# A change to a kernel

A Trainium2 kernel in raw Bass. Each change is traced through the code before it is run; then its result is given, and at the end why.

## The inputs

From the reference program:

~~~python
D_MODEL = 1024
BATCH = 1
SEQ = 512
DEPTH = 2
ALPHA = (2 * DEPTH) ** 0.25
BETA = (8 * DEPTH) ** -0.25
LN_EPS = 1e-5
A_HEADS = 8
A_HEAD_DIM = 64
IDX_HEADS = 8
IDX_DIM = 64
TOPK_MAX = 256
Q_BLOCK = 128
G_HEADS = 4
G_DK = 128
G_DV = 128
G_RANK = 16
G_TAU = 16.0
G_CHUNK = 64
M_INNER = 2 * D_MODEL
M_HEADS = 4
M_DH = M_INNER // M_HEADS
M_CONV = 4
M_QKV_BLOCK = 4
M_CHUNK = 64
D_FF = 4 * D_MODEL
A_WIDTH = A_HEADS * A_HEAD_DIM
G_WIDTH = G_HEADS * G_DV
EVEN_SPLITS = (A_HEADS * A_HEAD_DIM, A_HEAD_DIM, A_HEAD_DIM,
               IDX_HEADS * IDX_DIM, IDX_DIM, IDX_HEADS,
               G_HEADS * G_DK, G_HEADS * G_DK, G_HEADS * G_DV, G_HEADS * G_DV, G_RANK)
EVEN_COLS = sum(EVEN_SPLITS)
kernel_name = "hybrid_dsa_gla_mlstm_deepnorm"
_drawn_inputs = setup_inputs
def setup_inputs(seed: int = 0) -> dict:
    key = jax.random.key(seed)
    ks = iter(jax.random.split(key, 32))
    def nrm(shape, scale):
        return jax.random.normal(next(ks), shape, jnp.float32) * scale
    NE = (DEPTH + 1) // 2
    NO = DEPTH // 2
    nblk = M_INNER // M_QKV_BLOCK
    f_bias = jnp.linspace(3.0, 6.0, M_HEADS, dtype=jnp.float32)[None, :] + nrm((NO, M_HEADS), 0.01)
    i_bias = nrm((NO, M_HEADS), 0.1)
    return {
        "x": nrm((BATCH, SEQ, D_MODEL), 1.0),
        "ev_w_in": nrm((NE, D_MODEL, EVEN_COLS), D_MODEL ** -0.5),
        "ev_g_w2": nrm((NE, G_RANK, G_HEADS * G_DK), G_RANK ** -0.5),
        "ev_g_b2": nrm((NE, G_HEADS * G_DK), 0.1),
        "ev_g_norm": 1.0 + nrm((NE, G_HEADS, G_DV), 0.02),
        "ev_w_out": nrm((NE, A_WIDTH + G_WIDTH, D_MODEL), (A_WIDTH + G_WIDTH) ** -0.5 * BETA),
        "od_w_in": nrm((NO, D_MODEL, 2 * M_INNER), D_MODEL ** -0.5),
        "od_conv_w": nrm((NO, M_CONV, M_INNER), M_CONV ** -0.5),
        "od_conv_b": nrm((NO, M_INNER), 0.02),
        "od_w_q": nrm((NO, nblk, M_QKV_BLOCK, M_QKV_BLOCK), M_QKV_BLOCK ** -0.5),
        "od_w_k": nrm((NO, nblk, M_QKV_BLOCK, M_QKV_BLOCK), M_QKV_BLOCK ** -0.5),
        "od_w_v": nrm((NO, nblk, M_QKV_BLOCK, M_QKV_BLOCK), M_QKV_BLOCK ** -0.5),
        "od_w_gate": nrm((NO, 3 * M_INNER, 2 * M_HEADS), (3 * M_INNER) ** -0.5),
        "od_b_gate": jnp.concatenate([i_bias, f_bias], axis=-1),
        "od_skip": 1.0 + nrm((NO, M_INNER), 0.02),
        "od_norm": 1.0 + nrm((NO, M_HEADS, M_DH), 0.02),
        "od_w_out": nrm((NO, M_INNER, D_MODEL), M_INNER ** -0.5 * BETA),
        "ln1_g": 1.0 + nrm((DEPTH, D_MODEL), 0.02),
        "ln1_b": nrm((DEPTH, D_MODEL), 0.02),
        "ln2_g": 1.0 + nrm((DEPTH, D_MODEL), 0.02),
        "ln2_b": nrm((DEPTH, D_MODEL), 0.02),
        "mlp_w1": nrm((DEPTH, D_MODEL, D_FF), D_MODEL ** -0.5),
        "mlp_w2": nrm((DEPTH, D_FF, D_MODEL), D_FF ** -0.5 * BETA),
    }
def setup_inputs(seed=0):
    import zlib
    import numpy as np
    out = dict(_drawn_inputs(seed))
    spreads = {}
    factors = {'ev_g_w2': 3.042,
     'ev_g_b2': 7.019,
     'ev_g_norm': 8.0,
     'od_conv_b': 4.598,
     'od_skip': 8.0,
     'od_norm': 8.0}
    for name, (base, spread) in spreads.items():
        noise = np.random.default_rng([zlib.crc32(name.encode()), seed]).standard_normal(out[name].shape)
        drawn = base * np.exp(spread * noise) if base else spread * noise
        out[name] = __import__('jax').numpy.asarray(drawn.astype(out[name].dtype))
    for name, factor in factors.items():
        out[name] = (out[name] * factor).astype(out[name].dtype)
    return out
~~~

## The kernel

This version passes the check below. Parts that the changes do not touch are left out, as marked.

~~~python
from contextlib import ExitStack
import concourse.bass as bass
from concourse import mybir
F32 = mybir.dt.float32
F32R = mybir.dt.float32r
U32 = mybir.dt.uint32
ALU = mybir.AluOpType
ACT = mybir.ActivationFunctionType
AX = mybir.AxisListType
P = 128
SLOTS = 8
WIDE = 512
# ... lines 13 to 15 left out
A_HEADS, A_DIM, TOPK = 8, 64, 128
G_HEADS, G_DIM, G_RANK, G_TAU = 4, 128, 16, 16.0
M_HEADS, M_CONV, M_BLK = 4, 4, 4
def hybrid_trunk(nc, x, ev_w_in, ev_g_w2, ev_g_b2, ev_g_norm, ev_w_out, od_w_in, od_conv_w, od_conv_b,
                 od_w_q, od_w_k, od_w_v, od_w_gate, od_b_gate, od_skip, od_norm, od_w_out,
                 ln1_g, ln1_b, ln2_g, ln2_b, mlp_w1, mlp_w2, out):
    _, S, D = x.shape
    T = S // P
    KD = D // P
    DEPTH = ln1_g.shape[0]
    ALPHA = (2 * DEPTH) ** 0.25
    FF = mlp_w1.shape[2]
    CH = FF // WIDE
    INNER = od_w_out.shape[1]
    DH = INNER // M_HEADS
    CT = DH // P
# ... lines 32 to 46 left out
    LAPS = [column_lap(w_in, IQ, 512), small_lap, column_lap(w_in, AQ, 512), column_lap(w_in, GQ, 512),
            column_lap(w_in, GK, 512), column_lap(w_in, GV, 512), column_lap(w_in, GR, 512),
            column_lap(ev_w_out[0], 0, WIDE), column_lap(ev_w_out[0], WIDE, WIDE)]
    L_IQ, L_SMALL, L_AQ, L_GQ, L_GK, L_GV, L_GR, L_WO = range(8)
    WIDTHS = {L_SMALL: 232}
    def add_mlp(layer):
        base = len(LAPS)
# ... lines 54 to 59 left out
    L_MLP0 = add_mlp(0)
    L_XM = len(LAPS)
    for h in range(M_HEADS):
        LAPS.append(column_lap(od_w_in[0], h * WIDE, WIDE))
    L_GATE, L_PROJ = {}, {}
# ... lines 65 to 71 left out
    L_MLP1 = add_mlp(1)
    N_LAPS = len(LAPS)
    top = ExitStack()
    def sem(name):
        return top.enter_context(nc.semaphore(name))
    def sbuf(scope, name, shape, dt=F32):
        return scope.enter_context(nc.sbuf_tensor(name, shape, dt))
    with top:
        resid = sbuf(top, "resid", [P, T, D])
        xT_hi = sbuf(top, "xT_hi", [P, KD, S], F32R)
        xT_lo = sbuf(top, "xT_lo", [P, KD, S], F32R)
        w_raw = sbuf(top, "w_raw", [P, SLOTS, WIDE])
        w_hi = sbuf(top, "w_hi", [P, SLOTS, WIDE], F32R)
        w_lo = sbuf(top, "w_lo", [P, SLOTS, WIDE], F32R)
        ident = sbuf(top, "ident", [P, P])
        eps = sbuf(top, "eps", [P, 1])
        ones = sbuf(top, "ones", [P, P])
        ps = top.enter_context(nc.psum_tensor("ps", [P, 8, WIDE], F32))
        w_landed = [sem(f"w_landed{k}") for k in range(SLOTS)]
        w_rounded = sem("w_rounded")
        w_split = sem("w_split")
        w_used = sem("w_used")
        xp_done = sem("xp_done")
        xp_hi = sem("xp_hi")
        xp_lo = sem("xp_lo")
        added = sem("added")
        consts = sem("consts")
        dve_step = sem("dve_step")
        act_step = sem("act_step")
        pool_step = sem("pool_step")
        n_step = {"dve": 0, "act": 0, "pool": 0}
        n_added = [0]
        n_xp = [0]
        def stepper(eng, name, semaphore):
            def step(ins):
                n_step[name] += 1
                ins.then_inc(semaphore, 1)
                eng.wait_ge(semaphore, n_step[name])
            return step
        def load_tile(sp, lap, k, parts):
            if not (isinstance(lap, int) and lap == 0):
                sp.wait_ge(w_split, lap * SLOTS + k - SLOTS + 1)
            for col, src in parts:
                sp.dma_start(w_raw[:, k, col:col + src.shape[1]], src).then_inc(w_landed[k], 16)
        def load_lap(sp, lap):
            if lap < N_LAPS:
                for k in range(SLOTS):
                    load_tile(sp, lap, k, LAPS[lap](k))
        def landed(lap):
            before = not isinstance(lap, int) or lap >= L_SMALL
            return (lap + 1 + (len(small_lap(0)) - 1 if before else 0)) * 16
        def round_tile(act, lap, k, width=WIDE):
            act.wait_ge(w_landed[k], landed(lap))
            if not (isinstance(lap, int) and lap == 0):
                act.wait_ge(w_used, lap * SLOTS + k - SLOTS + 1)
            act.activation(w_hi[:, k, 0:width], w_raw[:, k, 0:width], ACT.Copy).then_inc(w_rounded, 1)
        def split_tile(dve, lap, k, width=WIDE):
# ... lines 129 to 137 stand in the diff
                for k in ks:
                    split_tile(dve, lap, k, WIDTHS.get(lap, WIDE) if isinstance(lap, int) else WIDE)
        def tile_T(pe, k, a_hi, a_lo, outs, first, last):
            for dst, c0, cn in outs:
                pe.matmul(dst, w_hi[:, k, c0:c0 + cn], a_hi, start=first, stop=False)
                pe.matmul(dst, w_hi[:, k, c0:c0 + cn], a_lo, start=False, stop=False)
                mm = pe.matmul(dst, w_lo[:, k, c0:c0 + cn], a_hi, start=False, stop=last)
            mm.then_inc(w_used, 1)
        def tile_N(pe, k, a_hi, a_lo, bank0, first, last):
            for t in range(T):
                ts = slice(t * P, (t + 1) * P)
                pe.matmul(ps[:, bank0 + t, :], a_hi[:, ts], w_hi[:, k, :], start=first, stop=False)
                pe.matmul(ps[:, bank0 + t, :], a_hi[:, ts], w_lo[:, k, :], start=False, stop=False)
                mm = pe.matmul(ps[:, bank0 + t, :], a_lo[:, ts], w_hi[:, k, :], start=False, stop=last)
# ... lines 152 to 156 left out
        def lap_N(pe, lap, bank0):
            for k in range(SLOTS):
                pe.wait_ge(w_split, lap * SLOTS + k + 1)
                tile_N(pe, k, xT_hi[:, k, :], xT_lo[:, k, :], bank0, k == 0, k == SLOTS - 1)
        def lap_rows(pe, lap, a_hi, a_lo, bank_left, bank_right, before_left, before_right):
            for half, bank0, before in ((0, bank_left, before_left), (1, bank_right, before_right)):
                before()
# ... lines 164 to 169 stand in the diff
            return (lap + 1) * SLOTS
        def add_half(dve, half, bank0):
            for t in range(T):
                r = resid[:, t, half * WIDE:(half + 1) * WIDE]
                dve.tensor_tensor(r, ps[:, bank0 + t, :], r, ALU.add).then_inc(added, 1)
        def transpose_pe(pe, src, t):
# ... lines 176 to 196 stand in the diff
        g_w2_all = sbuf(even, "g_w2", [64 + G_RANK, WIDE])
        g_w2 = g_w2_all[64:64 + G_RANK, :]
        g_b2 = sbuf(even, "g_b2", [65, WIDE])[64:65, :]
        x_landed, params = sem("x_landed"), sem("params")
        with nc.Block() as block:
            @block.sync
            def _(sp):
                for t in range(T):
                    sp.dma_start(resid[:, t, :], x[0, t * P:(t + 1) * P, :]).then_inc(x_landed, 16)
                load_lap(sp, 0)
                load_lap(sp, 1)
# ... lines 208 to 231 left out
            def _(pe):
                pe.wait_ge(consts, 1)
                pe.wait_ge(x_landed, 16 * T)
                for t in range(T):
                    transpose_pe(pe, resid, t)
            @block.scalar
            def _(act):
                act.dma_start(g_w2, ev_g_w2[0]).then_inc(params, 16)
                act.dma_start(g_b2, ev_g_b2[0:1, :]).then_inc(params, 16)
                for t in range(T):
                    transpose_act(act, 0, t)
                    act.mul(resid[:, t, :], resid[:, t, :], ALPHA)
                round_lap(act, 0)
            @block.vector
            def _(dve):
                for t in range(T):
                    transpose_dve(dve, 0, t)
                split_lap(dve, 0)
        n_xp[0] = 8
        gla_in = ExitStack()
# ... lines 252 to 280 left out
            def _(sp):
                for lap in range(L_IQ + 2, L_GR + 3):
                    load_lap(sp, lap)
# ... lines 284 to 389 left out
            def _(pool):
                step = stepper(pool, "pool", pool_step)
                def causal(ap, fill):
                    return pool.affine_select(out=ap, in_=ap, compare_op=ALU.is_ge, fill=fill, base=0,
                                              pattern=[[-1, P]], channel_multiplier=1)
                step(pool.memset(key_mask[:, 0, 0:P], 0.0))
                causal(key_mask[:, 0, 0:P], MASKED).then_inc(mask_ready, 1)
                for b in range(1, T):
                    pool.wait_ge(score_added, b * A_HEADS)
                    causal(score[:, b - 1, b * P:(b + 1) * P], NEG).then_inc(causal_done, 1)
                for b in range(1, T):
                    pool.wait_ge(chosen, b)
                    causal(key_mask[:, b, b * P:(b + 1) * P], MASKED).then_inc(mask_ready, 1)
# ... lines 403 to 520 left out
        with nc.Block() as block:
            @block.sync
            def _(sp):
                sp.dma_start(g_norm[:], ev_g_norm[0:1].rearrange("o h d -> o (h d)").broadcast_to([P, WIDE])
                             ).then_inc(g_norm_landed, 16)
# ... lines 526 to 638 left out
            def _(dve):
# ... lines 640 to 689 left out
                for c in range(T):
# ... lines 691 to 695 left out
                    for h in range(G_HEADS):
                        ins = dve.bn_aggr(g_mv[:, h, :], g_stat[:, h, :])
# ... lines 698 to 701 left out
                    for h in range(G_HEADS):
                        hs = slice(h * P, (h + 1) * P)
                        ins = dve.tensor_scalar(diff[:, 0, hs], ps[:, 4 + c, hs], g_mv[:, h, 0:1],
                                                g_std[:, c % 2, h:h + 1], ALU.subtract, ALU.mult)
                    step(ins)
                    dve.wait_ge(sg_ready, c + 1)
# ... lines 708 to 716 stand in the diff
            def _(pe):
                for t in range(T):
# ... lines 719 to 731 stand in the diff
                    transpose_dve(dve, base, t)
# ... lines 733 to 821 stand in the diff
            h_lo = sbuf(own, f"h_lo{m}", [P, 2, 4, S], F32R)
            HB = m * CH * 4
            AB = n_added[0]
            up = lambda c: L0 + 2 * c - 1
            down = lambda c: L0 + 2 * c + 2
            last = CH - 1
            DOWN_LAST = L0 + 2 * CH - 1
            assert CH % 2 == 0
# ... lines 830 to 835 stand in the diff
                        for k in range(SLOTS):
# ... lines 837 to 842 stand in the diff
                        for k in range(SLOTS):
                            pe.wait_ge(w_split, lap * SLOTS + k + 1)
                            tile_T(pe, k, xT_hi[:, k, :], xT_lo[:, k, :], full_banks(bank0), k == 0, k == SLOTS - 1)
                    def down_chunk(c, lap, par, bank_left, left_free, right_free):
                        pe.wait_ge(h_ready, HB + c * 4 + 4)
                        lap_rows(pe, lap, lambda kk: h_hi[:, par, kk, :], lambda kk: h_lo[:, par, kk, :],
                                 bank_left, 4 - bank_left, left_free, right_free)
                    def both(c, par, first=False):
# ... lines 851 to 853 left out
                        down_chunk(c, down(c), par, 4 * par,
                                   (lambda: None) if first else (lambda: pe.wait_ge(added, AB + c * 8)),
                                   lambda: pe.wait_ge(h_relu, HB + c * 4 + 8))
                    pe.wait_ge(xp_lo, n_xp[0])
                    up_chunk(0, L0, 0)
                    both(0, 0, first=True)
# ... lines 860 to 867 stand in the diff
                        act.wait_ge(w_used, lap * SLOTS + SLOTS)
                        act.wait_ge(h_ready, HB + c * 4) if not isinstance(c, int) or HB + c else None
                        for j in range(4):
                            act.activation(r_buf[:, j, :], ps[:, bank0 + j, :], ACT.Relu).then_inc(h_relu, 1)
                        if deep:
                            act.wait_ge(w_used, (lap - 1) * SLOTS)
                        for j in range(4):
                            act.wait_ge(h_relu, HB + c * 4 + j + 1)
                            act.activation(h_hi[:, par, j, :], r_buf[:, j, :], ACT.Square).then_inc(h_rounded, 1)
                    def both(c, par):
# ... lines 878 to 890 stand in the diff
                        for j in range(4):
                            dve.wait_ge(h_rounded, HB + c * 4 + j + 1)
                            dve.tensor_tensor(r_buf[:, j, :], r_buf[:, j, :], r_buf[:, j, :], ALU.mult).then_inc(h_sq, 1)
                        for j in range(4):
                            dve.wait_ge(h_sq, HB + c * 4 + j + 1)
                            dve.tensor_tensor(h_lo[:, par, j, :], r_buf[:, j, :], h_hi[:, par, j, :].bitcast(F32),
                                              ALU.subtract).then_inc(h_ready, 1)
                    def add_down(half, lap, bank0):
                        dve.wait_ge(w_used, lap * SLOTS + 4 + 4 * half)
                        add_half(dve, half, bank0)
                    def both(c, par):
                        split_lap(dve, down(c))
                        rest(c + 1, 1 - par)
                        split_lap(dve, up(c + 2), range(4))
# ... lines 905 to 926 stand in the diff
        val = sbuf(odd, "val", [P, T, INNER])
        qk_blk = sbuf(odd, "qk_blk", [P, NC, M_BLK])
        bd_mask = sbuf(odd, "bd_mask", [P, P // M_BLK, M_BLK])
# ... lines 930 to 951 left out
        PAD = M_CONV - 1
        N_PARAMS = 28
        with nc.Block() as block:
            @block.sync
            def _(sp):
# ... lines 957 to 970 left out
                for d in range(M_BLK):
                    for i in range(3):
                        param(g_rows[d:P:M_BLK, i, :, :], od_w_gate[0, i * INNER:(i + 1) * INNER].rearrange(
                            "(t j e) g -> j t (e g)", t=NC, e=M_BLK))
                    param(k_rows[d:P:M_BLK, :, :], od_w_k[0].rearrange("(t j) d e -> j t (d e)", t=NC))
                assert n_params[0] == N_PARAMS
                for lap in range(L_XM + 2, L_GATE[0] + 2):
                    load_lap(sp, lap)
            @block.gpsimd
            def _(pool):
                step = stepper(pool, "pool", pool_step)
                pool.memset(xm[:, :, :, 0:PAD], 0.0).then_inc(od_zero, 1)
# ... lines 983 to 996 left out
            def _(pe):
# ... lines 998 to 1025 left out
                pe.wait_ge(xm_out, CT * M_HEADS)
                from_group(M_HEADS - 1)
            @block.scalar
            def _(act):
# ... lines 1030 to 1035 stand in the diff
                    if g == 0:
                        act.wait_ge(od_zero, 2)
                        act.wait_ge(od_params, 16 * N_PARAMS)
# ... lines 1039 to 1043 left out
                    for j in range(CT):
# ... lines 1045 to 1047 left out
                        act.activation(conv[:, ct % 2, :], ps[:, j, :], ACT.Identity, bias=conv_b[:, ct:ct + 1],
                                       scale=conv_w[:, PAD, ct:ct + 1]).then_inc(conv0, 1)
# ... lines 1050 to 1055 left out
            def _(dve):
# ... lines 1057 to 1063 left out
                for i in range(3):
# ... lines 1065 to 1067 left out
                    if i == 1:
                        step(dve.tensor_tensor(g_fold[:, 0, :, :], g_fold[:, 0, :, :], g_fold[:, 1, :, :], ALU.add))
                dve.tensor_copy(g_mat[:, :, :, 0:4], g_fold[:, :, :, 0:4]).then_inc(fold_done, 1)
                dve.tensor_copy(g_mat[:, :, :, 32:36], g_fold[:, :, :, 4:8]).then_inc(fold_done, 1)
                def values_out(g):
# ... lines 1073 to 1078 stand in the diff
                        ct = g * CT + j
                        dve.wait_ge(conv0, ct + 1)
                        for tap in range(PAD):
                            ins = dve.scalar_tensor_tensor(out=conv[:, ct % 2, :], in0=xm[:, g % 2, j, tap:tap + S],
# ... lines 1083 to 1098 left out
        b_row = sbuf(rows, "b_row", [4, S])
# ... lines 1100 to 1105 left out
        sig_ready = sem("sig_ready")
        with nc.Block() as block:
            @block.sync
            def _(sp):
                load_lap(sp, L_GATE[0] + 2)
            @block.gpsimd
            def _(pool):
                step = stepper(pool, "pool", pool_step)
                pool.memset(one_row[:], 1.0).then_inc(row_const, 1)
                step(pool.memset(above[:], 0.0))
                step(pool.affine_select(out=above[:], in_=above[:], compare_op=ALU.is_ge, fill=MASKED, base=0,
                                        pattern=[[1, P]], channel_multiplier=-1))
            @block.scalar
            def _(act):
                step = stepper(act, "act", act_step)
                act.activation(i_row[:], gate_x[0:4, :], ACT.Identity, bias=gate_b[0:4, :])
                step(act.activation(f_rows[32:36, 0, :], gate_x[32:36, :], ACT.Identity, bias=gate_b[32:36, :]))
                step(act.activation(f_rows[32:36, 1, :], f_rows[32:36, 0, :], ACT.Abs))
                step(act.activation(f_rows[32:36, 1, :], f_rows[32:36, 1, :], ACT.Exp, scale=-1.0))
                act.activation(f_rows[32:36, 1, :], f_rows[32:36, 1, :], ACT.Ln, bias=1.0).then_inc(f_ready, 1)
                act.wait_ge(m_done, 1)
                act.activation(m_row[:], m_row[:], ACT.Exp, scale=-1.0).then_inc(em_ready, 1)
                round_lap(act, L_GATE[0] + 1)
                act.wait_ge(w_used, lap_done(L_GATE[0]))
                for t in range(T):
                    act.activation(hg[:, t, :], ps[:, 4 + t, :], ACT.Sigmoid).then_inc(sig_ready, 1)
# ... lines 1132 to 1148 left out
            def _(pe):
                lap_N(pe, L_GATE[0], 4)
                pe.wait_ge(a_ready, 1)
                for t in range(T):
                    pe.transpose(ps[:, 0, t * 4:t * 4 + 4], a_row[:, t * P:(t + 1) * P], ident[0:4, 0:4])
                pe.wait_ge(em_ready, 1)
                for t in range(T):
                    mm = pe.transpose(ps[:, 0, (T + t) * 4:(T + t) * 4 + 4], m_row[:, t * P:(t + 1) * P],
                                      ident[0:4, 0:4])
                mm.then_inc(cols_done, 1)
        rows.close()
        heads = ExitStack()
# ... lines 1161 to 1168 left out
        y_hi = sbuf(heads, "y_hi", [P, CT, S], F32R)
        y_lo = sbuf(heads, "y_lo", [P, CT, S], F32R)
# ... lines 1171 to 1173 left out
        den_mm, den_ready, num_mm, h_gated, h_var, h_stdr, h_normed = (
            sem("den_mm"), sem("den_ready"), sem("num_mm"), sem("h_gated"), sem("h_var"), sem("h_stdr"),
            sem("h_normed"))
        hT_mm, xs_ready, y_f32, y_rounded, y_ready = (sem("hT_mm"), sem("xs_ready"), sem("y_f32"), sem("y_rounded"),
                                                      sem("y_ready"))
        AB = n_added[0]
# ... lines 1180 to 1189 stand in the diff
                for h in range(M_HEADS):
                    for j in range(CT):
                        if h >= 1:
                            pool.wait_ge(z_mm, CT * (h - 1) + j + 1)
                        pool.tensor_tensor(
# ... lines 1195 to 1200 stand in the diff
                    pe.matmul(ps[:, far(h) + 3, :], ident[0:M_HEADS, h:h + 1].broadcast_to([M_HEADS, P]), neg_M[:], start=True, stop=True).then_inc(m_bc, 1)
                    for j in range(CT):
                        pe.wait_ge(bdqk_ready, h * CT + j + 1)
# ... lines 1204 to 1207 left out
                def dots(h):
                    pe.wait_ge(z_out, CT * (h + 1))
                    for i in range(T):
                        n = (T - i) * P
                        for j in range(CT):
                            mm = pe.matmul(ps[:, far(h) + i, 0:n], xcT[:, h * CT + j, i * P:(i + 1) * P],
# ... lines 1214 to 1217 left out
                def numerators(h):
# ... lines 1219 to 1223 left out
                    for t in range(T):
                        for i in range(t + 1):
                            mm = pe.matmul(ps[:, near(h) + t, :], lhs(i, t), val[:, i, h * DH:(h + 1) * DH],
                                           start=(i == 0), stop=(i == t))
                        mm.then_inc(num_mm, 1)
                def turn(h):
                    pe.wait_ge(h_normed, T * (h + 1))
                    for j in range(CT):
                        if h < LAST:
                            pe.wait_ge(z_out, CT * (h + 1) + j + 1)
                        for t in range(T):
                            mm = pe.transpose(ps[:, near(h) + j, t * P:(t + 1) * P], hg[:, t, j * P:(j + 1) * P],
                                              ident[:])
# ... lines 1237 to 1248 stand in the diff
                            pe.wait_ge(w_split, L_PROJ[h] * SLOTS + half * 4 + kk + 1)
                            tile_N(pe, half * 4 + kk, y_hi[:, kk, :], y_lo[:, kk, :], bank0, kk == 0, kk == 3)
                start(0)
                dots(0)
                for h in range(M_HEADS):
                    numerators(h)
                    if h < LAST:
                        pe.wait_ge(den_ready, h + 1)
                        lap_N(pe, L_GATE[h + 1], far(h))
# ... lines 1258 to 1268 stand in the diff
                    act.wait_ge(m_bc, h + 1)
                    act.activation(neg_all[:], ps[:, far(h) + 3, :], ACT.Copy).then_inc(m_bc_out, 1)
                    for j in range(CT):
                        act.wait_ge(z_mm, CT * h + j + 1)
                        act.activation(zT[:, j, :], ps[:, far(h) + j, :], ACT.Copy).then_inc(z_out, 1)
                def exponentials(h):
                    for i in range(T):
                        act.wait_ge(diag_ready, T * h + i + 1)
                        bias = a_col[:, 0, i, h:h + 1]
                        if i < T - 1:
                            act.activation(wts[:, OFF[i] + P:OFF[i] + (T - i) * P], neg_all[:, (i + 1) * P:], ACT.Exp,
                                           bias=bias)
# ... lines 1281 to 1283 left out
                for h in range(M_HEADS):
# ... lines 1285 to 1293 left out
                    for j in range(CT):
                        act.wait_ge(y_f32, CT * h + j + 1)
                        act.activation(y_hi[:, j, :], hg[:, j, :], ACT.Copy).then_inc(y_rounded, 1)
                    if h < LAST:
                        act.wait_ge(y_ready, CT * (h + 1))
                        act.wait_ge(w_used, lap_done(L_GATE[h + 1]))
# ... lines 1300 to 1306 stand in the diff
                def diagonals(h):
                    dve.wait_ge(m_bc_out, h + 1)
                    for i in range(T):
                        dve.tensor_tensor(wts[:, OFF[i]:OFF[i] + P], neg_all[:, i * P:(i + 1) * P], above[:],
                                          ALU.add).then_inc(diag_ready, 1)
# ... lines 1312 to 1321 left out
                for h in range(M_HEADS):
# ... lines 1323 to 1350 left out
                    for j in range(CT):
                        ct = h * CT + j
                        dve.scalar_tensor_tensor(out=hg[:, j, :], in0=ps[:, near(h) + j, :], scalar=norm_c[:, ct:ct + 1],
                                                 in1=xcT[:, ct, :], op0=ALU.mult, op1=ALU.add).then_inc(y_f32, 1)
                    for j in range(CT):
# ... lines 1356 to 1376 stand in the diff
def kernel(**inputs):
    import numpy as _np
    import concourse.bacc as _bacc
# ... lines 1380 to 1392 left out
~~~

## The check

Each version is built for the chip and then run in the instruction-level simulator with its race detector on. The run must end, and the outputs must be finite and agree with the reference within bounds. A version can fail by a data race, a semaphore race, a deadlock, NaN or inf, wrong values, a read of memory that it has not written, or a refusal by the build. The simulator fills memory that was never written with NaN and refuses most reads of bytes that still belong to an earlier tile.

## Change 1, to the kernel above

~~~diff
--- before.py
+++ after.py
@@ -129,9 +129,9 @@
             dve.wait_ge(w_rounded, lap * SLOTS + k + 1)
             dve.tensor_tensor(w_lo[:, k, 0:width], w_raw[:, k, 0:width], w_hi[:, k, 0:width].bitcast(F32),
                               ALU.subtract).then_inc(w_split, 1)
-        def round_lap(act, lap):
+        def round_lap(act, lap, ks=range(SLOTS)):
             if not isinstance(lap, int) or lap < N_LAPS:
-                for k in range(SLOTS):
+                for k in ks:
                     round_tile(act, lap, k, WIDTHS.get(lap, WIDE) if isinstance(lap, int) else WIDE)
         def split_lap(dve, lap, ks=range(SLOTS)):
             if not isinstance(lap, int) or lap < N_LAPS:
@@ -164,6 +164,26 @@
                 for kk in range(4):
                     pe.wait_ge(w_split, lap * SLOTS + half * 4 + kk + 1)
                     tile_N(pe, half * 4 + kk, a_hi(kk), a_lo(kk), bank0, kk == 0, kk == 3)
+        def by_tokens(pe, lap, parts, space, final=False):
+            for t in range(T):
+                ts = slice(t * P, (t + 1) * P)
+                for slots, a_hi, a_lo, bank0 in parts:
+                    for kk, k in enumerate(slots):
+                        if t == 0:
+                            pe.wait_ge(w_split, lap * SLOTS + k + 1)
+                        first, end = kk == 0, k == slots[-1]
+                        pe.matmul(ps[:, bank0 + t, :], a_hi(kk)[:, ts], w_hi[:, k, :], start=first, stop=False)
+                        pe.matmul(ps[:, bank0 + t, :], a_hi(kk)[:, ts], w_lo[:, k, :], start=False, stop=False)
+                        mm = pe.matmul(ps[:, bank0 + t, :], a_lo(kk)[:, ts], w_hi[:, k, :], start=False, stop=end)
+                        if t == T - 1:
+                            mm.then_inc(w_used, 1)
+                        elif k == SLOTS - 1:
+                            mm.then_inc(token_done, 1)
+                if t >= 2 and not final:
+                    norm_pe(pe, space, t - 2)
+            if not final:
+                for t in range(T - 2, T):
+                    norm_pe(pe, space, t)
         def full_banks(bank0):
             return [(ps[:, bank0 + j, :], j * P, P) for j in range(4)]
         def lap_done(lap):
@@ -176,21 +196,112 @@
             for half in range(2):
                 for j in range(4):
                     c = (4 * half + j) * P
-                    mm = pe.transpose(ps[:, 2 * t + half, j * P:(j + 1) * P], src[:, t, c:c + P], ident[:])
+                    mm = pe.transpose(ps[:, 4 * half + t, j * P:(j + 1) * P], src[:, t, c:c + P], ident[:])
                 mm.then_inc(xp_done, 1)
         def bank_as_tiles(b):
             return ps[:, b, :].rearrange("p (k q) -> p k q", k=4)
         def transpose_act(act, base, t):
             for half in range(2):
                 act.wait_ge(xp_done, base + 2 * t + half + 1)
-                act.activation(xT_hi[:, 4 * half:4 * half + 4, t * P:(t + 1) * P], bank_as_tiles(2 * t + half),
+                act.activation(xT_hi[:, 4 * half:4 * half + 4, t * P:(t + 1) * P], bank_as_tiles(4 * half + t),
                                ACT.Copy).then_inc(xp_hi, 1)
         def transpose_dve(dve, base, t):
             for half in range(2):
                 ap = (slice(None), slice(4 * half, 4 * half + 4), slice(t * P, (t + 1) * P))
                 dve.wait_ge(xp_hi, base + 2 * t + half + 1)
-                dve.tensor_tensor(xT_lo[ap], bank_as_tiles(2 * t + half), xT_hi[ap].bitcast(F32),
+                dve.tensor_tensor(xT_lo[ap], bank_as_tiles(4 * half + t), xT_hi[ap].bitcast(F32),
                                   ALU.subtract).then_inc(xp_lo, 1)
+        gb_landed, norm_var, norm_std, norm_scaled, norm_y = (sem("gb_landed"), sem("norm_var"), sem("norm_std"),
+                                                              sem("norm_scaled"), sem("norm_y"))
+        token_done = sem("token_done")
+        out_stored = sem("out_stored")
+        n_norm = [0]
+        HEAD_KS, TAIL_KS = range(0, 4), range(4, SLOTS)
+        def norm_space(scope, g_row, b_row, g_all=None, b_all=None):
+            i = n_norm[0]
+            n_norm[0] += 1
+            g_all = sbuf(scope, f"ln_g{i}", [P, D]) if g_all is None else g_all
+            b_all = sbuf(scope, f"ln_b{i}", [P, D]) if b_all is None else b_all
+            return (i, g_row, b_row, g_all, b_all, sbuf(scope, f"ln_stat{i}", [P, T, 2, 6]),
+                    sbuf(scope, f"ln_mv{i}", [P, T, 2]), sbuf(scope, f"ln_rstd{i}", [P, T]))
+        def norm_load(sp, space):
+            i, g_row, b_row, g_all, b_all = space[:5]
+            sp.dma_start(g_all[:], g_row.broadcast_to([P, D])).then_inc(gb_landed, 16)
+            sp.dma_start(b_all[:], b_row.broadcast_to([P, D])).then_inc(gb_landed, 16)
+        def norm_store(sp, space):
+            for t in range(T):
+                sp.wait_ge(norm_y, space[0] * T + t + 1)
+                sp.dma_start(out[0, t * P:(t + 1) * P, :], resid[:, t, :]).then_inc(out_stored, 16)
+            sp.wait_ge(out_stored, 16 * T)
+        def norm_dve(dve, space, lap, adds, final=False):
+            i, _, _, g_all, b_all, stat, mv, rstd = space
+            step = stepper(dve, "dve", dve_step)
+            done, base = i * T, n_xp[0]
+            def statistics(t):
+                if t < T - 1:
+                    dve.wait_ge(token_done, i * (T - 1) + t + 1)
+                else:
+                    dve.wait_ge(w_used, lap_done(lap))
+                for half, bank0 in adds:
+                    r = resid[:, t, half * WIDE:(half + 1) * WIDE]
+                    dve.tensor_tensor(r, ps[:, bank0 + t, :], r, ALU.add).then_inc(added, 1)
+                    n_added[0] += 1
+                dve.wait_ge(added, n_added[0])
+                dve.bn_stats(stat[:, t, 0, :], resid[:, t, 0:WIDE])
+                step(dve.bn_stats(stat[:, t, 1, :], resid[:, t, WIDE:]))
+                dve.bn_aggr(mv[:, t, :], stat[:, t, :, :].rearrange("p a b -> p (a b)")).then_inc(norm_var, 1)
+            def scale(t):
+                dve.wait_ge(norm_var, done + t + 1)
+                dve.wait_ge(norm_std, done + t + 1)
+                step(dve.reciprocal(rstd[:, t:t + 1], rstd[:, t:t + 1]))
+                ins = dve.tensor_scalar(resid[:, t, :], resid[:, t, :], mv[:, t, 0:1], rstd[:, t:t + 1],
+                                        ALU.subtract, ALU.mult)
+                if t < T - 1:
+                    ins.then_inc(norm_scaled, 1)
+                else:
+                    step(ins)
+                    dve.wait_ge(gb_landed, 32 * (i + 1))
+                    dve.tensor_tensor(resid[:, t, :], resid[:, t, :], g_all[:], ALU.mult).then_inc(norm_scaled, 1)
+            statistics(0)
+            for t in range(T):
+                if t + 1 < T:
+                    statistics(t + 1)
+                scale(t)
+                if t >= 2 and not final:
+                    transpose_dve(dve, base, t - 2)
+            if not final:
+                transpose_dve(dve, base, T - 2)
+                split_lap(dve, lap + 1, HEAD_KS)
+                transpose_dve(dve, base, T - 1)
+        def norm_pool(pool, space):
+            i, _, _, g_all, b_all = space[:5]
+            step = stepper(pool, "pool", pool_step)
+            pool.wait_ge(gb_landed, 32 * (i + 1))
+            for t in range(T):
+                pool.wait_ge(norm_scaled, i * T + t + 1)
+                if t < T - 1:
+                    step(pool.tensor_tensor(resid[:, t, :], resid[:, t, :], g_all[:], ALU.mult))
+                pool.tensor_tensor(resid[:, t, :], resid[:, t, :], b_all[:], ALU.add).then_inc(norm_y, 1)
+        def norm_act(act, space, lap, final=False):
+            i, mv, rstd = space[0], space[6], space[7]
+            def root(t):
+                act.wait_ge(norm_var, i * T + t + 1)
+                act.activation(rstd[:, t:t + 1], mv[:, t, 1:2], ACT.Sqrt, bias=eps[:, 0:1]).then_inc(norm_std, 1)
+            def turned(t):
+                if not final:
+                    transpose_act(act, n_xp[0], t)
+                    act.mul(resid[:, t, :], resid[:, t, :], ALPHA)
+            for t in range(T):
+                root(t)
+                if t >= 2:
+                    turned(t - 2)
+            turned(T - 2)
+            if not final:
+                round_lap(act, lap + 1, HEAD_KS)
+            turned(T - 1)
+        def norm_pe(pe, space, t):
+            pe.wait_ge(norm_y, space[0] * T + t + 1)
+            transpose_pe(pe, resid, t)
         even = ExitStack()
         level_mask = sbuf(even, "level_mask", [P, 8, P])
         tri_tau = sbuf(even, "tri_tau", [P, P])
@@ -708,9 +819,12 @@
                     step(dve.tensor_tensor(cat[:, c, WIDE:], o_norm, gr[:, c, :], ALU.mult))
         gla.close()
         base = n_xp[0]
+        n_xp[0] += 8
+        space = norm_space(gla_in, ln1_g[0:1], ln1_b[0:1])
         with nc.Block() as block:
             @block.sync
             def _(sp):
+                norm_load(sp, space)
                 load_lap(sp, L_MLP0)
                 load_lap(sp, L_MLP0 + 1)
             @block.tensor
@@ -719,13 +833,15 @@
                     transpose_pe(pe, cat, t)
                 pe.wait_ge(xp_lo, base + 8)
                 lap_N(pe, L_WO, 0)
-                lap_N(pe, L_WO + 1, 4)
+                pe.wait_ge(xp_lo, base + 8)
+                by_tokens(pe, L_WO + 1, [(range(SLOTS), lambda k: xT_hi[:, k, :], lambda k: xT_lo[:, k, :], 4)],
+                          space)
             @block.scalar
             def _(act):
                 for t in range(T):
                     transpose_act(act, base, t)
                 round_lap(act, L_WO + 1)
-                round_lap(act, L_MLP0)
+                norm_act(act, space, L_WO + 1)
             @block.vector
             def _(dve):
                 for t in range(T):
@@ -733,89 +849,19 @@
                 split_lap(dve, L_WO + 1)
                 dve.wait_ge(w_used, lap_done(L_WO))
                 add_half(dve, 0, 0)
-                split_lap(dve, L_MLP0)
-                dve.wait_ge(w_used, lap_done(L_WO + 1))
-                add_half(dve, 1, 4)
+                n_added[0] += T
+                norm_dve(dve, space, L_WO + 1, [(1, 4)])
+            @block.gpsimd
+            def _(pool):
+                norm_pool(pool, space)
         n_xp[0] += 8
-        n_added[0] += 8
         gla_in.close()
         even.close()
-        gb_landed, norm_var, norm_std, norm_scaled, norm_y = (sem("gb_landed"), sem("norm_var"), sem("norm_std"),
-                                                              sem("norm_scaled"), sem("norm_y"))
-        out_stored = sem("out_stored")
-        n_norm = [0]
-        def norm_stage(g_row, b_row, last=False):
-            own = ExitStack()
-            i = n_norm[0]
-            g_all = sbuf(own, f"ln_g{i}", [P, D])
-            b_all = sbuf(own, f"ln_b{i}", [P, D])
-            stat = sbuf(own, f"ln_stat{i}", [P, T, 2, 6])
-            mv = sbuf(own, f"ln_mv{i}", [P, T, 2])
-            rstd = sbuf(own, f"ln_rstd{i}", [P, T])
-            base, done = n_xp[0], i * T
-            with nc.Block() as block:
-                @block.sync
-                def _(sp):
-                    sp.dma_start(g_all[:], g_row.broadcast_to([P, D])).then_inc(gb_landed, 16)
-                    sp.dma_start(b_all[:], b_row.broadcast_to([P, D])).then_inc(gb_landed, 16)
-                    if last:
-                        for t in range(T):
-                            sp.wait_ge(norm_y, done + t + 1)
-                            sp.dma_start(out[0, t * P:(t + 1) * P, :], resid[:, t, :]).then_inc(out_stored, 16)
-                        sp.wait_ge(out_stored, 16 * T)
-                @block.vector
-                def _(dve):
-                    step = stepper(dve, "dve", dve_step)
-                    def statistics(t):
-                        dve.bn_stats(stat[:, t, 0, :], resid[:, t, 0:WIDE])
-                        step(dve.bn_stats(stat[:, t, 1, :], resid[:, t, WIDE:]))
-                        dve.bn_aggr(mv[:, t, :], stat[:, t, :, :].rearrange("p a b -> p (a b)")).then_inc(norm_var, 1)
-                    def scale(t):
-                        dve.wait_ge(norm_std, done + t + 1)
-                        step(dve.reciprocal(rstd[:, t:t + 1], rstd[:, t:t + 1]))
-                        step(dve.tensor_scalar(resid[:, t, :], resid[:, t, :], mv[:, t, 0:1], rstd[:, t:t + 1],
-                                               ALU.subtract, ALU.mult))
-                        dve.wait_ge(gb_landed, 32 * (i + 1))
-                        dve.tensor_tensor(resid[:, t, :], resid[:, t, :], g_all[:], ALU.mult).then_inc(norm_scaled, 1)
-                    statistics(0)
-                    dve.wait_ge(norm_var, done + 1)
-                    for t in range(T):
-                        if t + 1 < T:
-                            statistics(t + 1)
-                        scale(t)
-                        if t >= 2 and not last:
-                            transpose_dve(dve, base, t - 2)
-                    if not last:
-                        transpose_dve(dve, base, T - 2)
-                        transpose_dve(dve, base, T - 1)
-                @block.gpsimd
-                def _(pool):
-                    for t in range(T):
-                        pool.wait_ge(norm_scaled, done + t + 1)
-                        pool.tensor_tensor(resid[:, t, :], resid[:, t, :], b_all[:], ALU.add).then_inc(norm_y, 1)
-                @block.scalar
-                def _(act):
-                    for t in range(T):
-                        act.wait_ge(norm_var, done + t + 1)
-                        act.activation(rstd[:, t:t + 1], mv[:, t, 1:2], ACT.Sqrt, bias=eps[:, 0:1]).then_inc(norm_std, 1)
-                    if not last:
-                        for t in range(T):
-                            transpose_act(act, base, t)
-                            act.mul(resid[:, t, :], resid[:, t, :], ALPHA)
-                if not last:
-                    @block.tensor
-                    def _(pe):
-                        for t in range(T):
-                            pe.wait_ge(norm_y, done + t + 1)
-                            transpose_pe(pe, resid, t)
-            own.close()
-            n_norm[0] += 1
-            if not last:
-                n_xp[0] += 8
         h_relu, h_rounded, h_sq, h_ready = sem("h_relu"), sem("h_rounded"), sem("h_sq"), sem("h_ready")
         n_mlp = [0]
-        def mlp_stage(layer, L0):
+        def mlp_stage(layer, L0, final=False):
             own = ExitStack()
+            space = norm_space(own, ln2_g[layer:layer + 1], ln2_b[layer:layer + 1])
             m = n_mlp[0]
             r_buf = sbuf(own, f"r_buf{m}", [P, 4, S])
             h_hi = sbuf(own, f"h_hi{m}", [P, 2, 4, S], F32R)
@@ -830,6 +876,7 @@
             with nc.Block() as block:
                 @block.sync
                 def _(sp):
+                    norm_load(sp, space)
                     with sp.Fori(0, CH - 2) as c:
                         for k in range(SLOTS):
                             load_tile(sp, down(c), k, row_lap(mlp_w2[layer], c * WIDE)(k))
@@ -837,6 +884,8 @@
                             load_tile(sp, up(c + 2), k, up_lap(layer, c + 2)(k))
                     for lap in (down(CH - 2), DOWN_LAST, DOWN_LAST + 1, DOWN_LAST + 2):
                         load_lap(sp, lap)
+                    if final:
+                        norm_store(sp, space)
                 @block.tensor
                 def _(pe):
                     def up_chunk(c, lap, bank0):
@@ -860,8 +909,10 @@
                     with pe.Fori(0, CH // 2 - 1) as i:
                         both(i * 2 + 1, 1)
                         both(i * 2 + 2, 0)
-                    down_chunk(last, DOWN_LAST, 1, 0, lambda: pe.wait_ge(added, AB + last * 8 - 4),
-                               lambda: pe.wait_ge(added, AB + last * 8))
+                    pe.wait_ge(h_ready, HB + last * 4 + 4)
+                    pe.wait_ge(added, AB + last * 8)
+                    h_parts = (lambda kk: h_hi[:, 1, kk, :], lambda kk: h_lo[:, 1, kk, :])
+                    by_tokens(pe, DOWN_LAST, [(range(4), *h_parts, 0), (range(4, 8), *h_parts, 4)], space, final)
                 @block.scalar
                 def _(act):
                     def squares(c, lap, par, bank0, deep=True):
@@ -878,13 +929,14 @@
                         round_lap(act, down(c))
                         squares(c + 1, up(c + 1), 1 - par, 4 - 4 * par)
                         round_lap(act, up(c + 2))
+                    round_lap(act, L0, TAIL_KS)
                     round_lap(act, L0 + 1)
                     squares(0, L0, 0, 0, deep=False)
                     both(0, 0)
                     with act.Fori(0, CH // 2 - 1) as i:
                         both(i * 2 + 1, 1)
                         both(i * 2 + 2, 0)
-                    round_lap(act, DOWN_LAST + 1)
+                    norm_act(act, space, DOWN_LAST, final)
                 @block.vector
                 def _(dve):
                     def rest(c, par):
@@ -905,22 +957,23 @@
                         add_down(0, down(c), 4 * par)
                         split_lap(dve, up(c + 2), range(4, 8))
                         add_down(1, down(c), 4 - 4 * par)
+                    split_lap(dve, L0, TAIL_KS)
                     split_lap(dve, L0 + 1)
                     rest(0, 0)
                     both(0, 0)
                     with dve.Fori(0, CH // 2 - 1) as i:
                         both(i * 2 + 1, 1)
                         both(i * 2 + 2, 0)
-                    split_lap(dve, DOWN_LAST + 1, range(4))
-                    add_down(0, DOWN_LAST, 0)
-                    split_lap(dve, DOWN_LAST + 1, range(4, 8))
-                    add_down(1, DOWN_LAST, 4)
+                    n_added[0] += 8 * last
+                    norm_dve(dve, space, DOWN_LAST, [(0, 0), (1, 4)], final)
+                @block.gpsimd
+                def _(pool):
+                    norm_pool(pool, space)
             own.close()
             n_mlp[0] += 1
-            n_added[0] += 8 * CH
-        norm_stage(ln1_g[0:1], ln1_b[0:1])
+            if not final:
+                n_xp[0] += 8
         mlp_stage(0, L_MLP0)
-        norm_stage(ln2_g[0:1], ln2_b[0:1])
         odd = ExitStack()
         NC = INNER // P
         xcT = sbuf(odd, "xcT", [P, NC, S])
@@ -1030,6 +1083,7 @@
                 def silu(ct):
                     act.wait_ge(conv_done, ct + 1)
                     act.activation(xcT[:, ct, :], conv[:, ct % 2, :], ACT.Silu).then_inc(xc_ready, 1)
+                round_lap(act, L_XM, TAIL_KS)
                 for g in range(M_HEADS):
                     round_lap(act, L_XM + g + 1)
                     act.wait_ge(w_used, lap_done(L_XM + g))
@@ -1073,6 +1127,7 @@
                     for ct in range(g * CT, (g + 1) * CT):
                         dve.wait_ge(v_mm, ct + 1)
                         dve.tensor_copy(val[:, :, ct * P:(ct + 1) * P], bank_as_tiles(4 + ct % 3)).then_inc(v_out, 1)
+                split_lap(dve, L_XM, TAIL_KS)
                 for g in range(M_HEADS):
                     split_lap(dve, L_XM + g + 1)
                     for j in range(CT):
@@ -1180,10 +1235,15 @@
         near = lambda h: 4 if h % 2 == 0 else 0
         far = lambda h: 4 - near(h)
         LAST = M_HEADS - 1
+        space = norm_space(heads, ln1_g[1:2], ln1_b[1:2], val[:, 0, 0:D], val[:, 1, 0:D])
+        assert 2 * DH >= D
         with nc.Block() as block:
             @block.sync
             def _(sp):
                 for lap in range(L_GATE[0] + 3, L_MLP1 + 2):
+                    if lap == L_PROJ[2]:
+                        sp.wait_ge(num_mm, 2 * T)
+                        norm_load(sp, space)
                     load_lap(sp, lap)
             @block.gpsimd
             def _(pool):
@@ -1195,6 +1255,7 @@
                             bd_qk[:, j, :].rearrange("p (j e) -> p j e", e=M_BLK), bd_mask[:],
                             qk_blk[:, h * CT + j, :].unsqueeze(1).broadcast_to([P, P // M_BLK, M_BLK]),
                             ALU.mult).then_inc(bdqk_ready, 1)
+                norm_pool(pool, space)
             @block.tensor
             def _(pe):
                 def start(h):
@@ -1237,12 +1298,9 @@
                         mm.then_inc(hT_mm, 1)
                 def project(h):
                     pe.wait_ge(y_f32, CT * (h + 1))
-                    def right():
-                        if h < LAST:
-                            pe.wait_ge(sig_ready, T * (h + 2))
                     for half, bank0 in ((0, near(h)), (1, far(h))):
                         if half:
-                            right()
+                            pe.wait_ge(sig_ready, T * (h + 2))
                         for kk in range(4):
                             if half == 0:
                                 pe.wait_ge(y_ready, CT * h + kk + 1)
@@ -1258,11 +1316,15 @@
                         pe.wait_ge(h_gated, T * (h + 1))
                         start(h + 1)
                     turn(h)
-                    project(h)
                     if h < LAST:
+                        project(h)
                         pe.wait_ge(added, AB + 8 * h + 4)
                         dots(h + 1)
                         pe.wait_ge(added, AB + 8 * (h + 1))
+                pe.wait_ge(y_ready, CT * M_HEADS)
+                y_parts = (lambda kk: y_hi[:, kk, :], lambda kk: y_lo[:, kk, :])
+                by_tokens(pe, L_PROJ[LAST], [(range(4), *y_parts, near(LAST)), (range(4, 8), *y_parts, far(LAST))],
+                          space)
             @block.scalar
             def _(act):
                 def start(h):
@@ -1300,7 +1362,8 @@
                         for t in range(T):
                             act.activation(hg[:, t, :], ps[:, far(h) + t, :], ACT.Sigmoid).then_inc(sig_ready, 1)
                         exponentials(h + 1)
-                    round_lap(act, L_PROJ[h] + 1)
+                        round_lap(act, L_PROJ[h] + 1)
+                norm_act(act, space, L_PROJ[LAST])
             @block.vector
             def _(dve):
                 step = stepper(dve, "dve", dve_step)
@@ -1356,21 +1419,21 @@
                         dve.wait_ge(y_rounded, CT * h + j + 1)
                         dve.tensor_tensor(y_lo[:, j, :], hg[:, j, :], y_hi[:, j, :].bitcast(F32),
                                           ALU.subtract).then_inc(y_ready, 1)
-                    lap = L_PROJ[h]
-                    split_lap(dve, lap + 1, range(4))
-                    dve.wait_ge(w_used, lap * SLOTS + 4)
-                    add_half(dve, 0, near(h))
-                    split_lap(dve, lap + 1, range(4, 8))
-                    dve.wait_ge(w_used, lap * SLOTS + 8)
-                    add_half(dve, 1, far(h))
                     if h < LAST:
+                        lap = L_PROJ[h]
+                        split_lap(dve, lap + 1, range(4))
+                        dve.wait_ge(w_used, lap * SLOTS + 4)
+                        add_half(dve, 0, near(h))
+                        split_lap(dve, lap + 1, range(4, 8))
+                        dve.wait_ge(w_used, lap * SLOTS + 8)
+                        add_half(dve, 1, far(h))
                         weights(h + 1)
-        n_added[0] += 8 * M_HEADS
+                n_added[0] += 8 * LAST
+                norm_dve(dve, space, L_PROJ[LAST], [(0, near(LAST)), (1, far(LAST))])
+        n_xp[0] += 8
         heads.close()
         odd.close()
-        norm_stage(ln1_g[1:2], ln1_b[1:2])
-        mlp_stage(1, L_MLP1)
-        norm_stage(ln2_g[1:2], ln2_b[1:2], last=True)
+        mlp_stage(1, L_MLP1, final=True)
 _INS = ["x", "ev_w_in", "ev_g_w2", "ev_g_b2", "ev_g_norm", "ev_w_out", "od_w_in", "od_conv_w", "od_conv_b",
         "od_w_q", "od_w_k", "od_w_v", "od_w_gate", "od_b_gate", "od_skip", "od_norm", "od_w_out",
         "ln1_g", "ln1_b", "ln2_g", "ln2_b", "mlp_w1", "mlp_w2"]
~~~

### Trace

1. Hunks in order.
   - `round_lap` gains `ks`.
   - `by_tokens` is new: it uses banks `bank0+t`, `w_used` and `token_done`.
   - The transposes move from banks 2t+half to 4*half+t.
   - The norm helpers are new, with `HEAD_KS` = 0..3 and `TAIL_KS` = 4..7.
   - The output-projection block takes norm 0 in. DVE and ACT no longer treat all of `L_MLP0`.
   - `norm_stage` is removed. `mlp_stage` takes the norm in, with its loads, its final store and its tail rounding and splitting.
   - The `L_XM` block rounds and splits its tail.
   - The heads block loads norm parameters into `val[:, 0, 0:D]` and `val[:, 1, 0:D]`, sends its last projection through `by_tokens`, and takes norm 2 in.
   - The bookkeeping of `n_added` and `n_xp` changes.

2. Banks under the new transpose. Token t uses banks t and 4+t. In the projection block `by_tokens` fills banks 4..7, and `lap_N(pe, L_WO, 0)` filled 0..3. Could `norm_pe(0)` overwrite an unread sum in bank 0 or 4? It waits for `norm_y`, hence `norm_scaled`, hence `statistics(0)`, which waits `added` >= `n_added[0]`. That count covers `add_half(dve, 0, 0)` and the add from bank 4. PE meanwhile writes bank 5 or 6 while DVE reads 4. The wait on `added` closes it.

3. xT reuse. `transpose_act(0)` writes columns 0..127 of `xT_hi` while PE still works on token 3. Token 3 reads `[:, ts]` = 384..511 only. Columns 0..127 were last read by token 0, whose final matmul raised `token_done` to 1, the value `statistics(0)` waits for. The Trainium skill's TensorE page says matmuls complete in program order, so the one increment covers the token.

4. Counts of `token_done` and `w_used`. `token_done` rises at k=7 for t=0,1,2, three per norm, and the waits are i*3+1..i*3+3. `w_used` rises 8 times at t=3, and `statistics(3)` waits `lap_done(lap)`. With two parts, k=7 occurs only in the second, so both halves are complete. Counts agree.

5. Cycle inside a norm?
   - DVE order: stat0, stat1, scale0, stat2, scale1, stat3, scale2, transpose 0, scale3, transposes 1 and 2, split head, transpose 3.
   - ACT order: root0, root1, root2, turned0, root3, turned1, turned2, round head, turned3.
   - PE order: tokens 0,1,2, turn 0, token 3, turns 1,2,3.
   - PE's turn 0 needs scale0, which needs stat0, stat1 and root0, all satisfied by tokens 0 and 1. root2 needs stat2, which needs token 2 only. stat3 needs token 3, behind turn 0, which is available. scale3 needs root3, which follows turned0, and that needs turn 0.
   - No cycle among these engines.

6. The weight stream in the projection block. SP runs `load_lap(sp, L_MLP0)` and then `load_lap(sp, L_MLP0 + 1)`. `load_tile` begins with `sp.wait_ge(w_split, lap * SLOTS + k - SLOTS + 1)`. Let B = `L_MLP0 * SLOTS`. For lap `L_MLP0`, k=7 needs B, reached by `split_lap(dve, L_WO + 1)`. For lap `L_MLP0 + 1`:
   - k=0 needs B+1
   - k=3 needs B+4
   - k=4 needs B+5
   - k=7 needs B+8

7. Who raises `w_split` past B in this block? Before the change `split_lap(dve, L_MLP0)` gave all eight, up to B+8. Now the only split after `L_WO + 1` is `split_lap(dve, lap + 1, HEAD_KS)` in `norm_dve`, four increments, ending at B+4. ACT likewise rounds only slots 0..3. The other four are `split_lap(dve, L0, TAIL_KS)`, which stands in the next `nc.Block()`, inside `mlp_stage`. SP therefore parks at k=4, waiting for B+5 in the projection block.

8. Can DVE enter the next block while SP is parked? That depends on whether a block's end joins the engines. The unchanged code shows that it does between DVE and PE. `cat` is written by DVE (`step(dve.tensor_tensor(cat[:, c, WIDE:], ...))`), and the next block's PE starts with `transpose_pe(pe, cat, t)`, without any wait. Likewise the removed `norm_stage` opened with `bn_stats` of `resid` right after a block ending in `add_half`, with no wait on `added`. The Trainium skill's Vector page says program order does not make such a same-engine read safe. The hand-over of `cat` needs a join at the block end; the one within DVE needs a wait or a drain there.

9. Does SP take part in the join? No printed line has SP excused. The printed passing blocks keep SP two laps ahead but never past what its own block splits. The first block loads laps 0 and 1 and has `split_lap(dve, 0)`. The old projection block loaded `L_MLP0 + 1` and split `L_MLP0`. The old MLP loaded `DOWN_LAST + 2` and split all of `DOWN_LAST + 1`. With a join over all engines, SP waits for DVE's tail split, and DVE waits at the join for SP.

10. The same pattern elsewhere. `mlp_stage(0)` still loads `DOWN_LAST + 2`, while `DOWN_LAST + 1` = `L_XM` is split only at 0..3 there, its tail being in the `L_XM` block. The heads block loads up to `L_MLP1 + 1` and splits only the head of `L_MLP1`. All three non-final norms carry it; the last MLP does not, since its further laps are past `N_LAPS`.

11. MLP banks. The last chunk writes banks 0..3 and 4..7 after `pe.wait_ge(added, AB + last * 8)` and `h_ready` at HB+last*4+4. The up result in banks 4..7 was read by Relu before `h_ready`. DVE issues all adds of chunk last-1 before its norm, so that wait is met.

12. Heads block. `val[:, 0, 0:D]` spans columns 0..1023, heads 0 and 1 with DH=512. `sp.wait_ge(num_mm, 2 * T)` = 8 follows both heads' numerators. `project` now runs only for h<3, where `sig_ready` T*(h+2) reaches at most 16, its full total. PE's `y_ready` wait of 16 covers all `y_lo`.

13. Counters. Projection: `n_added` gains 4 and then 4. MLP: 8*last+8. Heads: 24+8. `n_xp` gains 8 per non-final norm plus 8 for `cat`. The removed initial norm wait is replaced by `dve.wait_ge(norm_var, ...)` in `scale`. The added GpSimd operands are all SBUF.

14. Space in an MLP: resid, both xT and three weight buffers are 96 KiB. r_buf, h_hi and h_lo are 40 KiB, and g and b add 8 KiB. This stays far below 208 KiB.

15. Weighing. Banks, xT columns and counters close. The fault met first is SP's wait for `w_split` >= B+5 in the projection block, whose increments stand beyond a block boundary that SP must itself reach. It does not depend on timing. The remaining doubt is whether SP joins the block end. The forecast is a deadlock in the projection block.

Verdict before the run: it deadlocks (chance of passing: 10 in 100).

### Result

The version deadlocked.

~~~text
DeadlockException: Deadlock detected!
simulate(): machine quiescent with 5 timeline(s) still parked — deadlock:
  Core 0: PL waits for SP, SP waits for DVE, DVE waits for PL.
  The program has branches, so an instruction said to be still to come may never run.
  Core 0: PL is stuck at I-3967 (EventSemaphore, just after kernel.py:284): barrier_Pool_Activation_PE_DVE_SP_gather (Sem96) is 3 and must be >= 4. SP I-3964 (Drain, just before kernel.py:229) would add 1, but comes 5 instructions after I-3453, where SP is stuck; 20 more instructions would add to it.
  Core 0: SP is stuck at I-3453 (DMACopy, kernel.py:115): w_split (Sem109) is 76 and must be >= 77. DVE I-5633 (TensorTensor, kernel.py:130) would add 1, but comes 2 instructions after I-3963, where DVE is stuck; 219 more instructions would add to it.
  Core 0: DVE is stuck at I-3963 (EventSemaphore, just before kernel.py:130): barrier_Pool_Activation_PE_DVE_SP_release (Sem97) is 0 and must be >= 1. PL I-3968 (EventSemaphore, just before kernel.py:283) would add 4, but comes 1 instruction after I-3967, where PL is stuck; 5 more instructions would add to it.
  Core 0: PE is stuck at I-3961 (EventSemaphore, just before kernel.py:142): barrier_Pool_Activation_PE_DVE_SP_release (Sem97) is 0 and must be >= 1. PL I-3968 (EventSemaphore, just before kernel.py:283) would add 4, but comes 1 instruction after I-3967, where PL is stuck; 5 more instructions would add to it.
  ... the rest is left out
~~~

## Trying a fix

Step 7 found it, and step 10 its two twins. B is 72, so SP's w_split at 76 against 77 is slot 4 of `L_MLP0 + 1`. The repair must issue the four tail loads beyond each boundary, beside their tail split, keeping the head loads and the split halves.

~~~diff
--- before.py
+++ after.py
@@ -114,7 +114,7 @@
             for col, src in parts:
                 sp.dma_start(w_raw[:, k, col:col + src.shape[1]], src).then_inc(w_landed[k], 16)
-        def load_lap(sp, lap):
+        def load_lap(sp, lap, ks=range(SLOTS)):
             if lap < N_LAPS:
-                for k in range(SLOTS):
+                for k in ks:
                     load_tile(sp, lap, k, LAPS[lap](k))
         def landed(lap):
@@ -827,5 +827,5 @@
                 norm_load(sp, space)
                 load_lap(sp, L_MLP0)
-                load_lap(sp, L_MLP0 + 1)
+                load_lap(sp, L_MLP0 + 1, HEAD_KS)
             @block.tensor
             def _(pe):
@@ -878,4 +878,5 @@
                 def _(sp):
                     norm_load(sp, space)
+                    load_lap(sp, L0 + 1, TAIL_KS)
                     with sp.Fori(0, CH - 2) as c:
                         for k in range(SLOTS):
@@ -884,5 +885,5 @@
                             load_tile(sp, up(c + 2), k, up_lap(layer, c + 2)(k))
                     for lap in (down(CH - 2), DOWN_LAST, DOWN_LAST + 1, DOWN_LAST + 2):
-                        load_lap(sp, lap)
+                        load_lap(sp, lap, HEAD_KS if lap == DOWN_LAST + 2 else range(SLOTS))
                     if final:
                         norm_store(sp, space)
@@ -1028,4 +1029,5 @@
                     param(k_rows[d:P:M_BLK, :, :], od_w_k[0].rearrange("(t j) d e -> j t (d e)", t=NC))
                 assert n_params[0] == N_PARAMS
+                load_lap(sp, L_XM + 1, TAIL_KS)
                 for lap in range(L_XM + 2, L_GATE[0] + 2):
                     load_lap(sp, lap)
@@ -1245,5 +1247,5 @@
                         sp.wait_ge(num_mm, 2 * T)
                         norm_load(sp, space)
-                    load_lap(sp, lap)
+                    load_lap(sp, lap, HEAD_KS if lap == L_MLP1 + 1 else range(SLOTS))
             @block.gpsimd
             def _(pool):
~~~

Each block now asks SP only for splits made in it. Every slot still receives its laps in order, so the `w_landed` totals stay. The tail loads precede the next lap's loads, and in the `L_XM` block they follow the parameter loads that DVE likely awaits. No space is added. The main risk is a second fault in the fused norms, or a left-out wait in the `L_XM` block that ties DVE's early work to ACT. Chance of passing: 80 in 100.

The patched version passed the check.

The pass confirms that the four tail loads belong beyond the boundary, and it shows no second fault in the fused norms; the patched version was not run on a chip. The patch cures the fault and keeps the split halves. It gives up having the tail tiles of three laps requested one block early. The hunks at `L_XM` and `L_MLP1` were not tested alone. The forecast's "likely" about the parameter loads rested on left-out lines.

## Why change 1 failed

The deciding rule, from the code and the message: a wait before a block-end barrier must be met by increments issued before that barrier. The barrier is made of the program's own semaphore instructions, so by this arithmetic a chip would hang too (not run); the Trainium skill lists unsatisfiable semaphore waits as a cause of hangs. Before the change, `split_lap(dve, L_MLP0)` in the same block protected these loads.

The trace in hindsight. The verdict before the run was right. Steps 6 and 7 decided it. Steps 8 and 9 inferred the join of all engines from unguarded hand-overs and from how far SP ran ahead; the name `barrier_Pool_Activation_PE_DVE_SP_gather` and SP's missing increment settle that doubt. Step 10's further places, in `mlp_stage(0)` and the heads block, were not reached by the failing run; the patched version has neither, since it defers the tail loads there too.

To carry over. When splitting or rounding of a tile moves past a block boundary, recompute for each load left in the earlier block the highest semaphore value it waits for, and compare it with the last increment made before that block's all-engine barrier.
